# A change to a kernel

A Trainium2 kernel in raw Bass. Each change is traced through the code before it is run; then its result is given, and at the end why.

## The inputs

From the reference program:

~~~python
D_MODEL = 1024
BATCH = 1
SEQ = 512
DEPTH = 2
GRID_W = 64
CTX_LEN = 256
N_MIXERS = 4
MIX_CONV = 0
MIX_POOL = 1
MIX_MLA = 2
MIX_CHUNK = 3
BRANCH = D_MODEL
EPS = 1e-6
CONV_WIDTH = 31
POOL_WINDOWS = (2, 4, 8, 16)
POOL_GROUP = BRANCH // len(POOL_WINDOWS)
MLA_HEADS = D_MODEL // 128
MLA_NOPE = 128
MLA_ROPE = 64
MLA_V = 128
MLA_Q_RANK = 3 * D_MODEL // 8
MLA_KV_RANK = D_MODEL // 4
MLA_KVC = MLA_KV_RANK + MLA_ROPE
MLA_SCALE = (MLA_NOPE + MLA_ROPE) ** -0.5
ROPE_THETA = 10000.0
Q_BLOCK = 128
CHUNK = 128
CHUNK_GROUPS = 8
CHUNK_GC = BRANCH // CHUNK_GROUPS
N_MIXERS_2 = 2
FOURIER_GROUPS = 4
FOURIER_GROUP_DIM = D_MODEL // FOURIER_GROUPS
RET_HEADS = 4
RET_QK_DIM = D_MODEL // RET_HEADS
RET_V_DIM = 2 * RET_QK_DIM
RET_CHUNK = 128
ROPE_BASE = 10000.0
D_FF = -(-8 * D_MODEL // (3 * 256)) * 256
_drawn_inputs = setup_inputs
def setup_inputs(seed=0):
    out = dict(first_inputs(seed))
    for name, value in second_inputs(seed + 1).items():
        if name != "x":
            out[name + "_2"] = value
    return out
def setup_inputs(seed=0):
    import zlib
    import numpy as np
    out = dict(_drawn_inputs(seed))
    spreads = {}
    factors = {'norm_g': 3.66,
     'b_mod': 6.531,
     'cv_db': 8.0,
     'cv_ln_g': 8.0,
     'cv_ln_b': 24.666,
     'pl_scale': 6.11,
     'b_ada_2': 3.622,
     'norm_mix_g_2': 56.96,
     'norm_ffn_g_2': 7.585,
     'final_norm_g_2': 7.746,
     'b_ada_final_2': 4.284}
    for name, (base, spread) in spreads.items():
        noise = np.random.default_rng([zlib.crc32(name.encode()), seed]).standard_normal(out[name].shape)
        drawn = base * np.exp(spread * noise) if base else spread * noise
        out[name] = jnp.asarray(drawn.astype(out[name].dtype))
    for name, factor in factors.items():
        out[name] = (out[name] * factor).astype(out[name].dtype)
    return out
~~~

## The kernel

This version passes the check below. Parts that the changes do not touch are left out, as marked.

~~~python
from contextlib import ExitStack
import numpy as np
import concourse.bass as bass
from concourse import mybir
F32 = mybir.dt.float32
F32R = mybir.dt.float32r
ALU = mybir.AluOpType
ACT = mybir.ActivationFunctionType
P = 128
T = 512
D = 1024
DC = D // P
EPS = 1e-6
TAPS = 31
HALO = TAPS // 2
ROW = T + 2 * HALO
WINDOWS = (2, 4, 8, 16)
PAD = WINDOWS[-1] // 2
GROUPS = 4
GD = D // GROUPS
HEADS = 4
DK = D // HEADS
DV = 2 * DK
FF = -(-8 * D // (3 * 256)) * 256
FC = FF // P
PARTS = (8, 8, FC - 16)
SLOTS = 4
UNIT = 1024
POOLED = 4
EARLY_CHUNKS = 3
MOD_COLS = 20 * DC
MOD_GROUPS = MOD_COLS // 4
MOD_1 = 12
V_C = 0
V_BIAS = V_C + 2 * DC
V_GAIN = V_BIAS + MOD_COLS
V_DW = V_GAIN + 7 * DC
V_DB = V_DW + TAPS * DC
V_LNG = V_DB + DC
V_LNB = V_LNG + DC
V_POOL = V_LNB + DC
V_COLS = V_POOL + DC
DVE_CHUNKS = ((0,), (2, 3), (4, 5), (6, 7))
PE_TAPS = 18
TAPS_APART = 16
ACT_TAPS = 13
BUSY = {"std": 1, "last square": 1, "norm": 2, "conv": 6, "squares": 3, "layer norm": 4, "first norm": 4, "constants": 8}
SHIFT = [3 * DC * n for n in range(7)]
G_START = 4
FIRST_PLACES = 10
BY_VECTOR = 2
BY_POOL = 4
# ... lines 53 to 57 left out
def starts(parts):
    at, found = 0, {}
    for name, n in parts:
        found[name] = at
        at += n
    return found, at
# ... lines 64 to 71 left out
def both_ffn(layer, n_in, n_out):
    return [x for p, n in enumerate(PARTS)
            for x in ((f"in{layer}{p}", n_in(n)), (f"out{layer}{p}", n_out))]
U0, N_UNITS = starts(
    [("cv_ab", 16), ("cv_g", 8), ("cv_out", 8), ("pl_v", 8), ("pl_g", 8), ("pl_grp", 4), ("pl_out", 8),
     ("fr_2", 4), ("fr_out", 8)] + both_ffn(0, lambda n: 2 * n, 8)
    + head_order(lambda kind, h: (f"{kind}{h}", 0 if kind in ("sc", "av") else 4))
    + both_ffn(1, lambda n: 2 * n, 8))
R0, _ = starts(
    [("cv_ab", 16), ("cv_g", 8), ("cv_out", 8), ("pl_v", 8), ("pl_g", 8), ("pl_grp", 8), ("pl_out", 8),
     ("fr_1", 8), ("fr_2", 12), ("fr_out", 8)] + both_ffn(0, lambda n: 2 * n, 8)
    + head_order(lambda kind, h: (f"{kind}{h}", 8 if kind == "ro" else 4))
    + both_ffn(1, lambda n: 2 * n, 8))
assert all(v % SLOTS == 0 for v in (*U0.values(), *R0.values()))
UH, RH = U0["qk2"] - U0["qk1"], R0["qk2"] - R0["qk1"]
ffn_z = lambda layer: [(f"f{layer}{p}", n) for p, n in enumerate(PARTS)]
Z0, _ = starts(
    [("cv", 8), ("pv", 8), ("pg", 8), ("fr", 8)] + ffn_z(0) + [("qk0", 4), ("p0", 4)]
    + [x for h in range(1, HEADS) for x in ((f"q{h}", 2), (f"k{h}", 2), (f"y{h - 1}", 4), (f"p{h}", 4))]
    + [(f"y{HEADS - 1}", 4)] + ffn_z(1))
ZH = Z0["q2"] - Z0["q1"]
SH = {n: i + 1 for i, n in enumerate((2,))}
RB = {n: i + 2 for i, n in enumerate(n for n in SH if n != 2)}
ZR0, _ = starts(
    [("cv", 8), ("pv", 8), ("fr", 4), ("qk0", 4)]
    + [x for h in range(1, HEADS) for x in ((f"q{h}", 2), (f"k{h}", 2), (f"y{h - 1}", 4))]
    + [(f"y{HEADS - 1}", 4)])
ZRH = ZR0["q2"] - ZR0["q1"]
STATS = ["n0", "cv", "n1", "n2", "n3", "n4"] + [f"h{h}" for h in range(HEADS)] + ["n5", "n6"]
ST = {name: i for i, name in enumerate(STATS)}
AHEAD = ('n2',)
XA0 = {s: DC * i for i, s in enumerate(AHEAD)}
SS0, _ = starts([x for s in STATS if s not in ("n0", "cv") for x in (
    [(s, 3)] if s[0] == "h" else [(s, DC if s in AHEAD else DC - 1)])])
SQ0, _ = starts([(s, 4 if s[0] == "h" else DC + (s in ("n1", "n3", "n4", "n5", "n6"))) for s in STATS])
BY_HALVES = {s: i for i, s in enumerate(("n1", "n3", "n4", "n5", "n6"))}
FRONT, BACK = slice(0, T // 2), slice(T // 2, T)
SPREAD = {s: i for i, s in enumerate(s for s in STATS if s != "n2" and s[0] != "h")}
H0 = {n: DC * i for i, n in enumerate((0, 1, 3, 4, 5, 6))}
TW = T // 2 + 2
TAPS_FIRST = TAPS + 1 + 4 * TAPS
TAPS_LEFT = TAPS_FIRST + 2 * (TAPS - PE_TAPS)
def build_program(nc, t):
    with ExitStack() as ctx:
        sem = lambda name: ctx.enter_context(nc.semaphore(name))
        sb = lambda name, shape, dt=F32: ctx.enter_context(nc.sbuf_tensor(name, shape, dt))
        w_raw = sb("w_raw", [P, SLOTS, UNIT])
        w_hi = sb("w_hi", [P, SLOTS, UNIT], F32R)
        w_lo = sb("w_lo", [P, SLOTS, UNIT], F32R)
        x = sb("x", [P, DC, T])
        h_hi = sb("h_hi", [P, DC, T], F32R)
        h_lo = sb("h_lo", [P, DC, T], F32R)
        f_hi = sb("f_hi", [P, 8, T], F32R)
        sq = sb("sq", [P, T])
        ssum = sb("ssum", [P, T])
        diag = sb("diag", [P, T])
        rb = sb("rb", [P, T])
# ... lines 129 to 135 left out
        mod = sb("mod", [P, MOD_COLS])
        aff = sb("aff", [P, DC])
        stdev = sb("stdev", [P, 4])
        dg_rest = sb("dg_rest", [P, 2, (PE_TAPS - TAPS_APART) * P])
# ... lines 140 to 146 left out
        def phase(*parts, above=8 * T):
            with ExitStack() as s:
                if above:
                    s.enter_context(nc.sbuf_tensor(f"above_{parts[0][0]}", [P, above], F32))
                return [s.enter_context(nc.sbuf_tensor(n, shape, dt)) for n, shape, dt in parts]
        f_lo, = phase(("f_lo", [P, 8, T], F32R), above=0)
        cv_dg, = phase(("cv_dg", [P, 2, TAPS_APART, P], F32), above=0)
        mods_ring, = phase(("mods_ring", [P, SLOTS, UNIT], F32))
        _, cv_y, cv_acc, cv_g = phase(
            ("under_cv", [P, SLOTS * UNIT], F32), ("cv_y", [P, DC * ROW], F32),
            ("cv_acc", [P, DC, T], F32), ("cv_g", [P, DC, T], F32))
        _, m_buf, z_buf, s_buf, pl_v, pl_s, pl_cnt, pl_g = phase(
            ("under_pl", [P, SLOTS * UNIT], F32),
            ("m_buf", [P, 2, T], F32), ("z_buf", [P, 2, T], F32), ("s_buf", [P, 2, T], F32),
            ("pl_v", [P, POOLED, T + 2 * PAD], F32), ("pl_s", [P, 2, T + 2 * PAD], F32),
            ("pl_cnt", [P, len(WINDOWS), T], F32), ("pl_g", [P, DC, T], F32))
# ... lines 163 to 169 left out
        _, _, fr_hi, fr_lo, ab_hi, ab_lo = phase(
            ("under_fr", [P, SLOTS * UNIT], F32), ("beside_fr", [P, 6 * T], F32),
            ("fr_hi", [P, 2, GD], F32R), ("fr_lo", [P, 2, GD], F32R),
            ("ab_hi", [P, 4, D], F32R), ("ab_lo", [P, 4, D], F32R))
        yh, sg, _, rot, mask, qk_hi, qk_lo, v_hi, v_lo = phase(
            ("yh", [P, 4, T], F32), ("sg", [P, 4, T], F32), ("beside_ret", [P, 4 * T], F32),
            ("rot", [P, 2, T], F32), ("mask", [P, T + 3 * P], F32),
            ("qk_hi", [P, 4, T], F32R), ("qk_lo", [P, 4, T], F32R),
            ("v_hi", [P, 4, DV], F32R), ("v_lo", [P, 4, DV], F32R))
        table = lambda b: b[:].rearrange("p (s c) n -> p s (c n)", s=SLOTS)[:, :, 0:2 * TW]
        tab_hi, tab_lo = table(h_hi), table(h_lo)
        ps = lambda name: ctx.enter_context(nc.psum_tensor(name, [P, T], F32))
        bank = [ps(f"bank{b}") for b in range(SLOTS)]
        ps_stat, ps_bc = ps("ps_stat"), ps("ps_bc")
        fr_bank = bank + [ps_bc, ps_stat] + bank[2:]
        c_all = ctx.enter_context(nc.psum_tensor("c_all", [P, 2 * T], F32))
        v_mean = mtmp
        pool_z = (ps_bc, ps_stat)
        head_sq = (sq[:], c_all[:, 0:T], c_all[:, T:2 * T], c_all[:, 0:T])
        turned = (m_buf[:, 0, :], ps_stat[:], m_buf[:, 1, :], c_all[:, 0:T])
        raw_in = [sem(f"raw_in{s}") for s in range(SLOTS)]
        mods_in = [sem(f"mods_in{s}") for s in range(SLOTS)]
# ... lines 192 to 196 left out
        lo_done = sem("lo_done")
        unit_used = sem("unit_used")
        tile_done = sem("tile_done")
        left = [sem(f"left_bank{b}") for b in range(SLOTS)]
# ... lines 201 to 206 left out
        mod_step = sem("mod_step")
        sq_ready, sum_step, sq_used = sem("sq_ready"), sem("sum_step"), sem("sq_used")
# ... lines 209 to 213 left out
        stat_done, std_ready, rstd_ready, bc_done, mean_done, centered, scaled = (
            sem(n) for n in ("stat_done", "std_ready", "rstd_ready", "bc_done", "mean_done", "centered", "scaled"))
        m_ready, hh_ready, hl_ready = sem("m_ready"), sem("hh_ready"), sem("hl_ready")
# ... lines 217 to 222 left out
        out_by_vector = sem("out_by_vector")
        x_front, bc_front, bc_back, m_front = sem("x_front"), sem("bc_front"), sem("bc_back"), sem("m_front")
        aff_ready, xa_hi, xa_lo, xa_used = sem("aff_ready"), sem("xa_hi"), sem("xa_lo"), sem("xa_used")
        sh_hi, sh_lo, sh_done, sh_copied, sh_ready = (
            sem(n) for n in ("sh_hi", "sh_lo", "sh_done", "sh_copied", "sh_ready"))
        def wait_unit(eng, name, n, i=0, per=SLOTS):
            eng.wait_ge(unit_used, per * i + (U0[name] + n + 1))
        def wait_left(eng, name, n, i=0, per=SLOTS):
            eng.wait_ge(left[n % SLOTS], (per // SLOTS) * i + ((R0[name] + n) // SLOTS + 1))
# ... lines 232 to 235 left out
        def _(sp):
# ... lines 237 to 346 left out
            four(f"g{HEADS - 1}", t["ret"], 16 * (HEADS - 1) + 8)
            for n in (HEADS - 2, HEADS - 1):
                four(f"ro{n}", t["ret"], 16 * n + 12)
            ffn(1, g)
            for c, done, n in ((0, out_ready, 1), (1, out_ready, 2), (6, out_ready, 3), (3, out_by_vector, 1),
                               (2, out_ready, 4), (7, out_ready, 5), (5, out_ready, 6), (4, out_by_vector, 2)):
                sp.wait_ge(done, n)
                sp.dma_start(t["y_t"][:, c, :], x[:, c, :]).then_inc(y_out, 16)
            sp.wait_ge(y_out, 16 * DC)
        @block.gpsimd
        def _(pool):
# ... lines 358 to 366 left out
            def lo_part(u, s):
                pool.wait_ge(hi_done, u + 1)
                pool.tensor_tensor(w_lo[:, s, :], w_raw[:, s, :], w_hi[:, s, :].bitcast(F32),
                                   ALU.subtract).then_inc(lo_done, 1)
            for u in range(SLOTS):
                lo_part(u, u)
            pool.wait_ge(rb_ready, 1)
            for c in range(BY_VECTOR, DC):
# ... lines 375 to 432 left out
            with pool.Fori(0, (N_UNITS - first) // SLOTS) as i:
                for s in range(SLOTS):
                    lo_part(SLOTS * i + (first + s), s)
            pool.wait_ge(rb_ready, 2)
            for c in (6, 7):
                pool.tensor_tensor(x[:, c, :], x[:, c, :], rb[:], ALU.mult).then_inc(xr_ready, 1)
        @block.scalar
        def _(act):
# ... lines 441 to 461 left out
            def std(stat, n):
                act.wait_ge(stat_done, stat + 1)
                act.wait_ge(const_ready, 1)
                act.activation(stdev[:], ps_stat[:, 0:4], ACT.Sqrt, bias=eps[:], scale=1.0 / n).then_inc(std_ready, 1)
            def norm(n):
                shift = mod[:, SHIFT[n]:SHIFT[n] + 1]
                act.wait_ge(m_front, BY_HALVES[f"n{n}"] + 1)
                act.activation(h_hi[:, 0, FRONT], m_buf[:, 0, FRONT], ACT.Identity, bias=shift)
                act.wait_ge(m_ready, H0[n] + 1)
                act.activation(h_hi[:, 0, BACK], m_buf[:, 0, BACK], ACT.Identity, bias=shift).then_inc(hh_ready, 1)
                for c in range(1, DC):
                    act.wait_ge(m_ready, H0[n] + c + 1)
                    act.activation(h_hi[:, c, :], m_buf[:, c % 2, :], ACT.Identity,
                                   bias=mod[:, SHIFT[n] + c:SHIFT[n] + c + 1]).then_inc(hh_ready, 1)
            def hi(dst, q):
                act.activation(dst, z_buf[:, q, :], ACT.Copy).then_inc(zh_ready, 1)
# ... lines 478 to 683 left out
                            hi(at(f_hi, 2 * i + q), q)
                            refill(name, 2 * q + 1, i)
                    out(f"out{layer}{p}", stat if p == len(PARTS) - 1 else None)
            ffn(0, "n4")
            std(ST["n4"], D)
            norm(4)
            def v_and_scores(h, n, first_refill):
# ... lines 691 to 772 left out
                if j % 2:
                    refill(name, j // 2)
            std(ST["n5"], D)
            norm(5)
            ffn(1, "n6")
            std(ST["n6"], D)
            act.wait_ge(m_front, BY_HALVES["n6"] + 1)
            act.activation(rb[:, FRONT], ps_stat[:, BACK], ACT.Copy)
            act.wait_ge(m_ready, H0[6] + 1)
# ... lines 782 to 788 left out
        def _(v):
            steps = {"mod": 0}
            def add_bias(a, n):
                v.wait_ge(msum_copied, -(-(a + n) // 4) - G_START)
                v.tensor_tensor(mod[:, a:a + n], mraw[:, a:a + n], vec[:, V_BIAS + a:V_BIAS + a + n],
                                ALU.add).then_inc(mod_step, 1)
                steps["mod"] += 1
# ... lines 796 to 825 left out
            def inverse(stat):
                v.wait_ge(std_ready, stat + 1)
                v.reciprocal(rstd[:], stdev[:]).then_inc(rstd_ready, 1)
            def norm(n, stat):
                inverse(stat)
                v.wait_ge(aff_ready, n)
                v.wait_ge(bc_front, BY_HALVES[f"n{n}"] + 1)
                v.scalar_tensor_tensor(m_buf[:, 0, FRONT], x[:, 0, FRONT], aff[:, 0:1], ps_stat[:, BACK],
                                       ALU.mult, ALU.mult).then_inc(m_front, 1)
                v.wait_ge(bc_back, BY_HALVES[f"n{n}"] + 1)
                v.scalar_tensor_tensor(m_buf[:, 0, BACK], x[:, 0, BACK], aff[:, 0:1], bank[3][:, BACK],
                                       ALU.mult, ALU.mult).then_inc(m_ready, 1)
                v.wait_ge(bc_done, SPREAD[STATS[stat]] + 1)
                for c in range(DC + 1):
                    if 0 < c < DC:
                        if c >= 2:
                            v.wait_ge(hl_ready, H0[n] + c - 1)
                        v.scalar_tensor_tensor(m_buf[:, c % 2, :], x[:, c, :], aff[:, c:c + 1], ps_bc[:],
                                               ALU.mult, ALU.mult).then_inc(m_ready, 1)
                    if c:
                        v.wait_ge(hh_ready, H0[n] + c)
                        v.scalar_tensor_tensor(h_lo[:, c - 1, :], m_buf[:, (c - 1) % 2, :],
                                               mod[:, SHIFT[n] + c - 1:SHIFT[n] + c],
                                               h_hi[:, c - 1, :].bitcast(F32), ALU.add,
                                               ALU.subtract).then_inc(hl_ready, 1)
# ... lines 851 to 1138 left out
                        sum_mods(g)
                        out(f"out{layer}{p}", n, stat_of, g=g + 1, blocks=(0, SLOTS, 0, SLOTS if p == 0 else 0))
                        g += 3 if p == 0 else 2
            ffn(0, 3, "n4", g)
            norm(4, ST["n4"])
            add_bias(SHIFT[4] + 2 * DC, DC)
            SSH = SS0["h1"] - SS0["h0"]
# ... lines 1146 to 1251 left out
            head_result(0, h, v_hi, v_lo, adds={0: 2, 2: 3})
            head_add(0, h - 1, (4, 5, 6, 7))
            out(f"ro{h}", 4, "n5", per_unit=2)
            norm(5, ST["n5"])
            ffn(1, 5, "n6")
            shift = lambda c: mod[:, SHIFT[6] + c:SHIFT[6] + c + 1]
            inverse(ST["n6"])
            v.wait_ge(aff_ready, 6)
# ... lines 1260 to 1269 left out
                    v.tensor_scalar(x[:, c, :], x[:, c, :], shift(c), None, ALU.add).then_inc(out_by_vector, 1)
        @block.tensor
        def _(pe):
            def three(out, w_h, w_l, m_h, m_l, start, stop):
                pe.matmul(out, w_h, m_h, start=start, stop=False)
                pe.matmul(out, w_h, m_l, start=False, stop=False)
                return pe.matmul(out, w_l, m_h, start=False, stop=stop)
            def bank_ready(name, n, i=0, per=SLOTS):
                before = (R0[name] + n) // SLOTS
                if not isinstance(i, int) or before:
# ... lines 1280 to 1355 left out
            def out(name, a_hi, a_lo, ready, together=SLOTS):
                four_tiles(name, 0, a_hi, a_lo, ready=ready, together=together)
                four_tiles(name, SLOTS, a_hi, a_lo)
# ... lines 1359 to 1520 left out
                    four_tiles(f"out{layer}{p}", 0, f_hi, f_lo, chunks, ready=z_part(f"f{layer}{p}"),
                               together=2)
                    four_tiles(f"out{layer}{p}", SLOTS, f_hi, f_lo, chunks)
            ffn(0, 3)
            stat("n4")
            spread_by_halves(ST["n4"])
            SSH = SS0["h1"] - SS0["h0"]
# ... lines 1528 to 1658 left out
                    project_unit(0, h, u, v_hi, v_lo, (1,))
            stat("n5")
            spread_by_halves(ST["n5"])
            ffn(1, 5)
            stat("n6")
            spread_by_halves(ST["n6"])
TD_HEAD = 8 + 3 * GROUPS
def tiles_of(w):
    k, n = w.shape
    return w.reshape(k // P, P, n // P, P).transpose(2, 1, 0, 3).reshape(n // P, P, k)
def columns(v):
    return v.reshape(-1, P).T
def layout(a):
# ... lines 1672 to 1703 left out
        w = a["w_ffn_out_2"][layer]
        out[f"ff_out{layer}"] = np.concatenate([tiles_of(w[:8 * P]), tiles_of(w[8 * P:16 * P])])
        out[f"ff_tail{layer}"] = tiles_of(w[16 * P:])
    w_in, w_out = a["w_ret_in_2"][0], a["w_ret_out_2"][0]
    ret = []
    for h in range(HEADS):
        q, k = (tiles_of(w_in[:, o + h * DK:o + (h + 1) * DK]) for o in (0, HEADS * DK))
# ... lines 1711 to 1732 left out
    half = DK // 2
# ... lines 1734 to 1741 left out
def kernel(**inputs):
# ... lines 1743 to 1747 left out
    t = {n: nc.dram_tensor(n + "_in", v.shape, F32, kind="ExternalInput").ap() for n, v in arrays.items()}
    t["y_t"] = nc.dram_tensor("y_t", (P, DC, T), F32, kind="ExternalOutput").ap()
# ... lines 1750 to 1753 left out
~~~

## The check

Each version is built for the chip and then run in the instruction-level simulator with its race detector on. The run must end, and the outputs must be finite and agree with the reference within bounds. A version can fail by a data race, a semaphore race, a deadlock, NaN or inf, wrong values, a read of memory that it has not written, or a refusal by the build. The simulator fills memory that was never written with NaN and refuses most reads of bytes that still belong to an earlier tile. The race detector takes semaphore waits and drains, with what follows from them, as order. Queue order serves between TensorE's matmuls and transposes, except in the row-tile case below; on another engine it does not order a compute instruction's write after an earlier compute instruction's read, whatever the distance. It also counts as data races, when nothing orders them, two engines on one PSUM bank and 32-partition quadrant, reads included; two matmuls from different row tiles of one tiling mode into one bank and quadrant; and two Pool instructions in which different Q7 cores both read or both write the same 16 partitions, the cores being counted from each operand's start partition. A wait on an engine's compute instruction covers its earlier compute instructions. Most reads of SBUF or PSUM bytes last written under another tensor's name are refused, padding included.

## Change 1, to the kernel above

~~~diff
--- before.py
+++ after.py
@@ -24,6 +24,9 @@
 FF = -(-8 * D // (3 * 256)) * 256
 FC = FF // P
 PARTS = (8, 8, FC - 16)
+H = T // 2
+BLOCKS = 7
+LEFT_A11, LEFT_S3, LEFT_S1, LEFT_A12, LEFT_S2, LEFT_A22, LEFT_S4 = range(BLOCKS)
 SLOTS = 4
 UNIT = 1024
 POOLED = 4
@@ -76,20 +79,23 @@
     [("cv_ab", 16), ("cv_g", 8), ("cv_out", 8), ("pl_v", 8), ("pl_g", 8), ("pl_grp", 4), ("pl_out", 8),
      ("fr_2", 4), ("fr_out", 8)] + both_ffn(0, lambda n: 2 * n, 8)
     + head_order(lambda kind, h: (f"{kind}{h}", 0 if kind in ("sc", "av") else 4))
-    + both_ffn(1, lambda n: 2 * n, 8))
+    + [("in10", 4)])
 R0, _ = starts(
     [("cv_ab", 16), ("cv_g", 8), ("cv_out", 8), ("pl_v", 8), ("pl_g", 8), ("pl_grp", 8), ("pl_out", 8),
      ("fr_1", 8), ("fr_2", 12), ("fr_out", 8)] + both_ffn(0, lambda n: 2 * n, 8)
     + head_order(lambda kind, h: (f"{kind}{h}", 8 if kind == "ro" else 4))
-    + both_ffn(1, lambda n: 2 * n, 8))
+    + [("in10", 4)])
 assert all(v % SLOTS == 0 for v in (*U0.values(), *R0.values()))
 UH, RH = U0["qk2"] - U0["qk1"], R0["qk2"] - R0["qk1"]
 ffn_z = lambda layer: [(f"f{layer}{p}", n) for p, n in enumerate(PARTS)]
 Z0, _ = starts(
     [("cv", 8), ("pv", 8), ("pg", 8), ("fr", 8)] + ffn_z(0) + [("qk0", 4), ("p0", 4)]
     + [x for h in range(1, HEADS) for x in ((f"q{h}", 2), (f"k{h}", 2), (f"y{h - 1}", 4), (f"p{h}", 4))]
-    + [(f"y{HEADS - 1}", 4)] + ffn_z(1))
+    + [(f"y{HEADS - 1}", 4)])
 ZH = Z0["q2"] - Z0["q1"]
+PAIRS = [x for p, n in enumerate(PARTS)
+         for x in ([("in", p, c) for c in range(0 if p else 2, n)] + [("out", p, m) for m in range(0, DC, 2)])]
+half_width = lambda q: PARTS[PAIRS[q][1]] // 2 * P if PAIRS[q][0] == "out" else 4 * P
 SH = {n: i + 1 for i, n in enumerate((2,))}
 RB = {n: i + 2 for i, n in enumerate(n for n in SH if n != 2)}
 ZR0, _ = starts(
@@ -119,6 +125,9 @@
         w_hi = sb("w_hi", [P, SLOTS, UNIT], F32R)
         w_lo = sb("w_lo", [P, SLOTS, UNIT], F32R)
         x = sb("x", [P, DC, T])
+        with nc.sbuf_tensor("over_h_hi", [P, DC, T], F32) as over_h_hi:
+            with nc.sbuf_tensor("over_h_lo", [P, DC, T], F32) as over_h_lo:
+                pass
         h_hi = sb("h_hi", [P, DC, T], F32R)
         h_lo = sb("h_lo", [P, DC, T], F32R)
         f_hi = sb("f_hi", [P, 8, T], F32R)
@@ -176,6 +185,12 @@
             ("rot", [P, 2, T], F32), ("mask", [P, T + 3 * P], F32),
             ("qk_hi", [P, 4, T], F32R), ("qk_lo", [P, 4, T], F32R),
             ("v_hi", [P, 4, DV], F32R), ("v_lo", [P, 4, DV], F32R))
+        ht_hi, ht_lo, ft_hi, ft_lo = phase(
+            ("ht_hi", [P, DC, T], F32R), ("ht_lo", [P, DC, T], F32R),
+            ("ft_hi", [P, 8, T], F32R), ("ft_lo", [P, 8, T], F32R))
+        _, h_raw, _, g_raw = phase(
+            ("under_h_raw", [P, 2, DC * T], F32), ("h_raw", [P, DC, T], F32),
+            ("under_g_raw", [P, 6, T], F32), ("g_raw", [P, 2, T], F32))
         table = lambda b: b[:].rearrange("p (s c) n -> p s (c n)", s=SLOTS)[:, :, 0:2 * TW]
         tab_hi, tab_lo = table(h_hi), table(h_lo)
         ps = lambda name: ctx.enter_context(nc.psum_tensor(name, [P, T], F32))
@@ -185,6 +200,18 @@
         c_all = ctx.enter_context(nc.psum_tensor("c_all", [P, 2 * T], F32))
         v_mean = mtmp
         pool_z = (ps_bc, ps_stat)
+        p1, p5, u2, t7 = (over_h_hi[:, 2 * n, H:] for n in range(4))
+        c11, c12, c21, c22 = (over_h_lo[:, 2 * n, H:] for n in range(4))
+        s1_of = lambda q: w_raw[:, 2 * (q % 2) + 1, 0:half_width(q)]
+        s2_sum, s3_sum, s4_sum = rb, diag, dg_rest[:].rearrange("p q n -> p (q n)")
+        z_pair = (sq, ssum)
+        t_sums = c_all
+        def left_raw(q, j):
+            h, even, odd = half_width(q), 2 * (q % 2), 2 * (q % 2) + 1
+            return (w_raw[:, even, 0:h], s3_sum[:, 0:h], s1_of(q), w_raw[:, even, h:2 * h], s2_sum[:, 0:h],
+                    w_raw[:, odd, h:2 * h], s4_sum[:, 0:h])[j]
+        def left_block(w, q, j):
+            return w[:, j // 2, (j % 2) * T:(j % 2) * T + half_width(q)]
         head_sq = (sq[:], c_all[:, 0:T], c_all[:, T:2 * T], c_all[:, 0:T])
         turned = (m_buf[:, 0, :], ps_stat[:], m_buf[:, 1, :], c_all[:, 0:T])
         raw_in = [sem(f"raw_in{s}") for s in range(SLOTS)]
@@ -223,6 +250,11 @@
         out_by_vector = sem("out_by_vector")
         x_front, bc_front, bc_back, m_front = sem("x_front"), sem("bc_front"), sem("bc_back"), sem("m_front")
         aff_ready, xa_hi, xa_lo, xa_used = sem("aff_ready"), sem("xa_hi"), sem("xa_lo"), sem("xa_used")
+        s_sum, s_hi, s_lo, half_done = sem("s_sum"), sem("s_hi"), sem("s_lo"), sem("half_done")
+        copied, combined, gated = sem("copied"), sem("combined"), sem("gated")
+        z_made, t_sum, ft_hi_done, ft_lo_done = sem("z_made"), sem("t_sum"), sem("ft_hi_done"), sem("ft_lo_done")
+        ht_sum, ht_hi_done, ht_lo_done = sem("ht_sum"), sem("ht_hi_done"), sem("ht_lo_done")
+        std_silu, x_part = sem("std_silu"), sem("x_part")
         sh_hi, sh_lo, sh_done, sh_copied, sh_ready = (
             sem(n) for n in ("sh_hi", "sh_lo", "sh_done", "sh_copied", "sh_ready"))
         def wait_unit(eng, name, n, i=0, per=SLOTS):
@@ -347,7 +379,18 @@
             four(f"g{HEADS - 1}", t["ret"], 16 * (HEADS - 1) + 8)
             for n in (HEADS - 2, HEADS - 1):
                 four(f"ro{n}", t["ret"], 16 * n + 12)
-            ffn(1, g)
+            four("in10", t["ff_in1"], 0)
+            for q, (kind, p, n) in enumerate(PAIRS):
+                for s in (2 * (q % 2), 2 * (q % 2) + 1):
+                    if q < 2:
+                        sp.wait_ge(lo_done, U0["in10"] + s + 1)
+                    else:
+                        sp.wait_ge(s_lo, BLOCKS * (q - 1))
+                    if kind == "in":
+                        src = t["ff_in1"][2 * (sum(PARTS[:p]) + n) + s % 2]
+                    else:
+                        src = t["ff_out1"][8 * p + n + s % 2] if p < 2 else t["ff_tail1"][n + s % 2]
+                    sp.dma_start(w_raw[:, s, 0:2 * half_width(q)], src).then_inc(raw_in[s], 16)
             for c, done, n in ((0, out_ready, 1), (1, out_ready, 2), (6, out_ready, 3), (3, out_by_vector, 1),
                                (2, out_ready, 4), (7, out_ready, 5), (5, out_ready, 6), (4, out_by_vector, 2)):
                 sp.wait_ge(done, n)
@@ -368,6 +411,11 @@
                 pool.wait_ge(hi_done, u + 1)
                 pool.tensor_tensor(w_lo[:, s, :], w_raw[:, s, :], w_hi[:, s, :].bitcast(F32),
                                    ALU.subtract).then_inc(lo_done, 1)
+            def half_lo_parts(q):
+                for j in range(BLOCKS):
+                    pool.wait_ge(s_hi, BLOCKS * q + j + 1)
+                    pool.tensor_tensor(left_block(w_lo, q, j), left_raw(q, j), left_block(w_hi, q, j).bitcast(F32),
+                                       ALU.subtract).then_inc(s_lo, 1)
             for u in range(SLOTS):
                 lo_part(u, u)
             pool.wait_ge(rb_ready, 1)
@@ -433,6 +481,28 @@
             with pool.Fori(0, (N_UNITS - first) // SLOTS) as i:
                 for s in range(SLOTS):
                     lo_part(SLOTS * i + (first + s), s)
+            for q in range(2):
+                for s in (2 * q, 2 * q + 1):
+                    pool.wait_ge(raw_in[s], 16 * (N_UNITS // SLOTS + 1))
+                a11, a12, a22 = left_raw(q, LEFT_A11), left_raw(q, LEFT_A12), left_raw(q, LEFT_A22)
+                s1, n = s1_of(q), 4 * q
+                if q:
+                    pool.wait_ge(s_lo, LEFT_S3 + 1)
+                pool.tensor_tensor(s3_sum[:], a11, s1, ALU.subtract).then_inc(s_sum, 1)
+                pool.wait_ge(s_sum, n + 1)
+                pool.tensor_tensor(s1, s1, a22, ALU.add).then_inc(s_sum, 1)
+                pool.wait_ge(s_sum, n + 2)
+                if q:
+                    pool.wait_ge(s_lo, LEFT_S2 + 1)
+                pool.tensor_tensor(s2_sum[:], s1, a11, ALU.subtract).then_inc(s_sum, 1)
+                pool.wait_ge(s_sum, n + 3)
+                if q:
+                    pool.wait_ge(s_lo, LEFT_S4 + 1)
+                pool.tensor_tensor(s4_sum, a12, s2_sum[:], ALU.subtract).then_inc(s_sum, 1)
+                if q == 0:
+                    half_lo_parts(0)
+            for q in range(1, len(PAIRS)):
+                half_lo_parts(q)
             pool.wait_ge(rb_ready, 2)
             for c in (6, 7):
                 pool.tensor_tensor(x[:, c, :], x[:, c, :], rb[:], ALU.mult).then_inc(xr_ready, 1)
@@ -463,15 +533,16 @@
                 act.wait_ge(stat_done, stat + 1)
                 act.wait_ge(const_ready, 1)
                 act.activation(stdev[:], ps_stat[:, 0:4], ACT.Sqrt, bias=eps[:], scale=1.0 / n).then_inc(std_ready, 1)
-            def norm(n):
+            def norm(n, scaled=None):
                 shift = mod[:, SHIFT[n]:SHIFT[n] + 1]
+                at_chunk = lambda c: m_buf[:, c % 2, :] if scaled is None else scaled[:, c, :]
                 act.wait_ge(m_front, BY_HALVES[f"n{n}"] + 1)
-                act.activation(h_hi[:, 0, FRONT], m_buf[:, 0, FRONT], ACT.Identity, bias=shift)
+                act.activation(h_hi[:, 0, FRONT], at_chunk(0)[:, FRONT], ACT.Identity, bias=shift)
                 act.wait_ge(m_ready, H0[n] + 1)
-                act.activation(h_hi[:, 0, BACK], m_buf[:, 0, BACK], ACT.Identity, bias=shift).then_inc(hh_ready, 1)
+                act.activation(h_hi[:, 0, BACK], at_chunk(0)[:, BACK], ACT.Identity, bias=shift).then_inc(hh_ready, 1)
                 for c in range(1, DC):
                     act.wait_ge(m_ready, H0[n] + c + 1)
-                    act.activation(h_hi[:, c, :], m_buf[:, c % 2, :], ACT.Identity,
+                    act.activation(h_hi[:, c, :], at_chunk(c), ACT.Identity,
                                    bias=mod[:, SHIFT[n] + c:SHIFT[n] + c + 1]).then_inc(hh_ready, 1)
             def hi(dst, q):
                 act.activation(dst, z_buf[:, q, :], ACT.Copy).then_inc(zh_ready, 1)
@@ -684,6 +755,102 @@
                             hi(at(f_hi, 2 * i + q), q)
                             refill(name, 2 * q + 1, i)
                     out(f"out{layer}{p}", stat if p == len(PARTS) - 1 else None)
+            def half_hi(q, j):
+                if q >= len(PAIRS):
+                    return
+                if j in (LEFT_A11, LEFT_A12, LEFT_A22):
+                    act.wait_ge(raw_in[2 * (q % 2) + (j == LEFT_A22)], 16 * (N_UNITS // SLOTS + q // 2 + 1))
+                else:
+                    act.wait_ge(s_sum, 4 * q + 1 + (LEFT_S3, LEFT_S1, LEFT_S2, LEFT_S4).index(j))
+                if q:
+                    act.wait_ge(half_done, BLOCKS * (q - 1) + j + 1)
+                else:
+                    wait_unit(act, "in10", j // 2)
+                act.activation(left_block(w_hi, q, j), left_raw(q, j), ACT.Copy).then_inc(s_hi, 1)
+            def copy_half(q, j, b, to, read_by):
+                act.wait_ge(half_done, BLOCKS * q + j + 1)
+                if q:
+                    act.wait_ge(combined, 5 * (q - 1) + read_by)
+                act.activation(to, bank[b][:, 0:H], ACT.Copy).then_inc(copied, 1)
+            def chunk_hi(c):
+                act.wait_ge(z_made, c + 1)
+                k = c % 8
+                cols = slice(0, T) if c % 2 else FRONT
+                act.activation(f_hi[:, k, cols], z_pair[c % 2][:, cols], ACT.Copy).then_inc(ft_hi_done, 1)
+            def sums_hi(c):
+                k = (c - 1) % 8
+                act.wait_ge(t_sum, 2 * (c + 1))
+                act.activation(ft_hi[:, k:k + 2, :].rearrange("p a n -> p (a n)"), t_sums[:],
+                               ACT.Copy).then_inc(ft_hi_done, 1)
+            def last_ffn(stat):
+                everywhere = slice(0, None, 2), slice(1, None, 2)
+                def ht_part(n, chunks, cols):
+                    act.wait_ge(ht_sum, n)
+                    act.activation(ht_hi[:, chunks, cols], h_raw[:, chunks, cols], ACT.Copy).then_inc(ht_hi_done, 1)
+                even, odd = everywhere
+                ht_part(1, even, FRONT)
+                ht_part(5, even, BACK)
+                def std_gate(n):
+                    wait_unit(act, "in10", 2 * n)
+                    act.activation(g_raw[:, n, :], bank[2 * n][:], ACT.Silu).then_inc(left[2 * n], 1)
+                std_gate(0)
+                half_hi(0, 0)
+                half_hi(0, 1)
+                half_hi(0, 2)
+                half_hi(0, 3)
+                ht_part(9, odd, BACK)
+                chunk_hi(0)
+                std_gate(1)
+                half_hi(0, 4)
+                half_hi(0, 5)
+                ht_part(13, odd, FRONT)
+                half_hi(0, 6)
+                late = None
+                for q, (kind, p, n) in enumerate(PAIRS):
+                    c = sum(PARTS[:p]) + n - 1 if kind == "in" else sum(PARTS[:p + 1]) - 1 if n == 0 else None
+                    if c is not None and kind == "out":
+                        chunk_hi(c)
+                    copy_half(q, LEFT_A11, 0, p1, 2)
+                    half_hi(q + 1, 0)
+                    if c is not None and kind == "out":
+                        sums_hi(c)
+                    elif c is not None and (n or p == 0):
+                        chunk_hi(c)
+                    half_hi(q + 1, 1)
+                    if c is not None and kind == "in" and n and n % 2 == 0:
+                        sums_hi(c)
+                    copy_half(q, LEFT_S1, 3, p5, 1)
+                    half_hi(q + 1, 2)
+                    half_hi(q + 1, 3)
+                    copy_half(q, LEFT_S2, 0, u2, 5)
+                    half_hi(q + 1, 4)
+                    if kind == "in":
+                        act.wait_ge(combined, 5 * q + 3)
+                        act.activation(c22, c22, ACT.Silu).then_inc(gated, 1)
+                        act.wait_ge(combined, 5 * q + 4)
+                        act.activation(c21, c21, ACT.Silu).then_inc(gated, 1)
+                    half_hi(q + 1, 5)
+                    half_hi(q + 1, 6)
+                    if kind == "out" and p == len(PARTS) - 1:
+                        m = 4 * (4 * p + n // 2)
+                        if n == 0:
+                            load_table(ACT.Sqrt)
+                        if n < DC - 2:
+                            act.wait_ge(x_part, m + 3)
+                            square(stat, n, x[:, n + 1, :])
+                            act.wait_ge(x_part, m + 4)
+                            square(stat, n + 1, x[:, n, :])
+                        else:
+                            act.wait_ge(sum_step, SS0[stat] + n)
+                            act.wait_ge(x_part, m + 1)
+                            act.activation(sq[:, FRONT], x[:, n, FRONT], ACT.Square)
+                            act.wait_ge(x_part, m + 2)
+                            act.activation(sq[:, BACK], x[:, n + 1, BACK], ACT.Square).then_inc(sq_ready, 1)
+                            act.wait_ge(sum_step, SS0[stat] + n + 1)
+                            act.wait_ge(x_part, m + 3)
+                            act.activation(sq[:, FRONT], x[:, n + 1, FRONT], ACT.Square).then_inc(sq_ready, 1)
+                            act.wait_ge(x_part, m + 4)
+                            act.activation(sq[:, BACK], x[:, n, BACK], ACT.Square).then_inc(sq_ready, 1)
             ffn(0, "n4")
             std(ST["n4"], D)
             norm(4)
@@ -773,8 +940,8 @@
                 if j % 2:
                     refill(name, j // 2)
             std(ST["n5"], D)
-            norm(5)
-            ffn(1, "n6")
+            norm(5, h_raw)
+            last_ffn("n6")
             std(ST["n6"], D)
             act.wait_ge(m_front, BY_HALVES["n6"] + 1)
             act.activation(rb[:, FRONT], ps_stat[:, BACK], ACT.Copy)
@@ -826,25 +993,26 @@
             def inverse(stat):
                 v.wait_ge(std_ready, stat + 1)
                 v.reciprocal(rstd[:], stdev[:]).then_inc(rstd_ready, 1)
-            def norm(n, stat):
+            def norm(n, stat, scaled=None):
+                at_chunk = lambda c: m_buf[:, c % 2, :] if scaled is None else scaled[:, c, :]
                 inverse(stat)
                 v.wait_ge(aff_ready, n)
                 v.wait_ge(bc_front, BY_HALVES[f"n{n}"] + 1)
-                v.scalar_tensor_tensor(m_buf[:, 0, FRONT], x[:, 0, FRONT], aff[:, 0:1], ps_stat[:, BACK],
+                v.scalar_tensor_tensor(at_chunk(0)[:, FRONT], x[:, 0, FRONT], aff[:, 0:1], ps_stat[:, BACK],
                                        ALU.mult, ALU.mult).then_inc(m_front, 1)
                 v.wait_ge(bc_back, BY_HALVES[f"n{n}"] + 1)
-                v.scalar_tensor_tensor(m_buf[:, 0, BACK], x[:, 0, BACK], aff[:, 0:1], bank[3][:, BACK],
+                v.scalar_tensor_tensor(at_chunk(0)[:, BACK], x[:, 0, BACK], aff[:, 0:1], bank[3][:, BACK],
                                        ALU.mult, ALU.mult).then_inc(m_ready, 1)
                 v.wait_ge(bc_done, SPREAD[STATS[stat]] + 1)
                 for c in range(DC + 1):
                     if 0 < c < DC:
-                        if c >= 2:
+                        if c >= 2 and scaled is None:
                             v.wait_ge(hl_ready, H0[n] + c - 1)
-                        v.scalar_tensor_tensor(m_buf[:, c % 2, :], x[:, c, :], aff[:, c:c + 1], ps_bc[:],
+                        v.scalar_tensor_tensor(at_chunk(c), x[:, c, :], aff[:, c:c + 1], ps_bc[:],
                                                ALU.mult, ALU.mult).then_inc(m_ready, 1)
                     if c:
                         v.wait_ge(hh_ready, H0[n] + c)
-                        v.scalar_tensor_tensor(h_lo[:, c - 1, :], m_buf[:, (c - 1) % 2, :],
+                        v.scalar_tensor_tensor(h_lo[:, c - 1, :], at_chunk(c - 1),
                                                mod[:, SHIFT[n] + c - 1:SHIFT[n] + c],
                                                h_hi[:, c - 1, :].bitcast(F32), ALU.add,
                                                ALU.subtract).then_inc(hl_ready, 1)
@@ -1139,6 +1307,155 @@
                         sum_mods(g)
                         out(f"out{layer}{p}", n, stat_of, g=g + 1, blocks=(0, SLOTS, 0, SLOTS if p == 0 else 0))
                         g += 3 if p == 0 else 2
+            def left_sums(q, which):
+                if q < 2 or q >= len(PAIRS):
+                    return
+                a11, a12, a22 = left_raw(q, LEFT_A11), left_raw(q, LEFT_A12), left_raw(q, LEFT_A22)
+                s1, h, n = s1_of(q), half_width(q), 4 * q
+                before = BLOCKS * (q - 1)
+                if which == 0:
+                    for s in (2 * (q % 2), 2 * (q % 2) + 1):
+                        v.wait_ge(raw_in[s], 16 * (N_UNITS // SLOTS + q // 2 + 1))
+                    v.wait_ge(s_lo, before + LEFT_S3 + 1)
+                    v.tensor_tensor(s3_sum[:, 0:h], a11, s1, ALU.subtract).then_inc(s_sum, 1)
+                    v.wait_ge(s_sum, n + 1)
+                    v.tensor_tensor(s1, s1, a22, ALU.add).then_inc(s_sum, 1)
+                else:
+                    v.wait_ge(s_sum, n + 2)
+                    v.wait_ge(s_lo, before + LEFT_S2 + 1)
+                    v.tensor_tensor(s2_sum[:, 0:h], s1, a11, ALU.subtract).then_inc(s_sum, 1)
+                    v.wait_ge(s_sum, n + 3)
+                    v.wait_ge(s_lo, before + LEFT_S4 + 1)
+                    v.tensor_tensor(s4_sum[:, 0:h], a12, s2_sum[:, 0:h], ALU.subtract).then_inc(s_sum, 1)
+            def chunk_lo(c):
+                k = c % 8
+                cols = slice(0, T) if c % 2 else FRONT
+                v.wait_ge(ft_hi_done, 3 * (c // 2) + c % 2 + 1)
+                v.tensor_tensor(f_lo[:, k, cols], z_pair[c % 2][:, cols], f_hi[:, k, cols].bitcast(F32),
+                                ALU.subtract).then_inc(ft_lo_done, 1)
+            def chunk_sums(c):
+                n = 2 * (c - 1)
+                b11, b12, b21, b22 = (z[:, cols] for z in z_pair for cols in (FRONT, BACK))
+                t1, t3, t4, t2 = (t_sums[:, i * H:(i + 1) * H] for i in range(4))
+                v.wait_ge(z_made, c + 1)
+                if c > 1:
+                    v.wait_ge(ft_lo_done, 3 * (c // 2))
+                v.tensor_tensor(t1, b12, b11, ALU.subtract).then_inc(t_sum, 1)
+                v.tensor_tensor(t3, b22, b12, ALU.subtract).then_inc(t_sum, 1)
+                v.wait_ge(t_sum, n + 1)
+                v.tensor_tensor(t2, b22, t1, ALU.subtract).then_inc(t_sum, 1)
+                v.wait_ge(t_sum, n + 3)
+                v.tensor_tensor(t4, b21, t2, ALU.subtract).then_inc(t_sum, 1)
+            def sums_lo(c):
+                k = (c - 1) % 8
+                rows = lambda b: b[:, k:k + 2, :].rearrange("p a n -> p (a n)")
+                v.wait_ge(ft_hi_done, 3 * (c // 2 + 1))
+                v.tensor_tensor(rows(ft_lo), t_sums[:], rows(ft_hi).bitcast(F32), ALU.subtract).then_inc(ft_lo_done, 1)
+            def last_ffn(n5, stat):
+                even, odd = slice(0, None, 2), slice(1, None, 2)
+                shift = lambda c: mod[:, SHIFT[n5] + c:SHIFT[n5] + c + 1]
+                v.wait_ge(hl_ready, H0[n5] + DC)
+                v.wait_ge(m_ready, H0[n5] + DC)
+                v.tensor_tensor(aff[:, 0:DC // 2], mod[:, SHIFT[n5] + 1:SHIFT[n5] + DC:2], mod[:, SHIFT[n5]:SHIFT[n5] + DC:2],
+                                ALU.subtract).then_inc(mod_step, 1)
+                steps["mod"] += 1
+                def ht_part(n, chunks, cols):
+                    v.wait_ge(ht_hi_done, n)
+                    v.tensor_tensor(ht_lo[:, chunks, cols], h_raw[:, chunks, cols], ht_hi[:, chunks, cols].bitcast(F32),
+                                    ALU.subtract).then_inc(ht_lo_done, 1)
+                def std_up(c):
+                    wait_unit(v, "in10", 2 * c + 1)
+                    wait_left(v, "in10", 2 * c)
+                    v.tensor_tensor(z_pair[c][:], bank[2 * c + 1][:], g_raw[:, c, :], ALU.mult).then_inc(z_made, 1)
+                v.tensor_tensor(h_raw[:, even, FRONT], h_raw[:, even, BACK], h_raw[:, even, FRONT],
+                                ALU.subtract).then_inc(ht_sum, 1)
+                v.wait_ge(mod_step, steps["mod"])
+                v.wait_ge(ht_sum, 1)
+                for j in range(0, DC, 2):
+                    v.scalar_tensor_tensor(h_raw[:, j, BACK], h_raw[:, j + 1, BACK], aff[:, j // 2:j // 2 + 1],
+                                           h_raw[:, j, BACK], ALU.add, ALU.subtract).then_inc(ht_sum, 1)
+                ht_part(1, even, FRONT)
+                ht_part(2, even, BACK)
+                v.wait_ge(ht_sum, 5)
+                for j in range(0, DC, 2):
+                    v.scalar_tensor_tensor(h_raw[:, j + 1, BACK], h_raw[:, j + 1, BACK], shift(j + 1),
+                                           h_raw[:, j, FRONT], ALU.add, ALU.subtract).then_inc(ht_sum, 1)
+                std_up(0)
+                v.wait_ge(ht_sum, 9)
+                for j in range(0, DC, 2):
+                    v.scalar_tensor_tensor(h_raw[:, j + 1, FRONT], h_raw[:, j + 1, FRONT], shift(j + 1),
+                                           h_raw[:, j + 1, BACK], ALU.add, ALU.subtract).then_inc(ht_sum, 1)
+                ht_part(3, odd, BACK)
+                ht_part(4, odd, FRONT)
+                chunk_lo(0)
+                std_up(1)
+                chunk_sums(1)
+                chunk_lo(1)
+                sums_lo(1)
+                for q, (kind, p, n) in enumerate(PAIRS):
+                    half = lambda j: v.wait_ge(half_done, BLOCKS * q + j + 1)
+                    done = lambda i: v.wait_ge(combined, 5 * q + i)
+                    half(LEFT_S1)
+                    v.wait_ge(copied, 3 * q + 2)
+                    if q:
+                        v.wait_ge(combined, 5 * (q - 1) + 3)
+                    v.tensor_tensor(t7, bank[2][:, 0:H], p5, ALU.add).then_inc(combined, 1)
+                    def update(c, cols, value):
+                        v.scalar_tensor_tensor(x[:, c, cols], value, gate(n5, c), x[:, c, cols], ALU.mult,
+                                               ALU.add).then_inc(x_part, 1)
+                    half(LEFT_A12)
+                    if q and PAIRS[q - 1][0] == "in":
+                        v.wait_ge(z_made, sum(PARTS[:PAIRS[q - 1][1]]) + PAIRS[q - 1][2] + 1)
+                    elif q:
+                        v.wait_ge(x_part, 4 * sum(k == "out" for k, _, _ in PAIRS[:q]))
+                    v.tensor_tensor(c11, bank[1][:, 0:H], p1, ALU.add).then_inc(combined, 1)
+                    if kind == "out":
+                        done(2)
+                        update(n, FRONT, c11)
+                    half(LEFT_S2)
+                    v.wait_ge(copied, 3 * q + 3)
+                    done(1)
+                    v.tensor_tensor(c22, bank[0][:, 0:H], t7, ALU.add).then_inc(combined, 1)
+                    if kind == "out":
+                        done(3)
+                        update(n + 1, BACK, c22)
+                    half(LEFT_A22)
+                    v.tensor_tensor(c21, bank[2][:, 0:H], u2, ALU.add).then_inc(combined, 1)
+                    if kind == "out":
+                        done(4)
+                        update(n + 1, FRONT, c21)
+                    early = kind == "in" and n < PARTS[p] - 1 or kind == "out" and n < DC - 2
+                    if early:
+                        left_sums(q + 2, 0)
+                    half(LEFT_S4)
+                    v.tensor_tensor(c12, bank[3][:, 0:H], u2, ALU.add).then_inc(combined, 1)
+                    done(5)
+                    if kind == "in":
+                        c = sum(PARTS[:p]) + n
+                        z = z_pair[c % 2]
+                        if c % 2 == 0:
+                            v.wait_ge(ft_lo_done, 3 * (c // 2))
+                        v.wait_ge(gated, 2 * (sum(k == "in" for k, _, _ in PAIRS[:q])) + 2)
+                        v.tensor_tensor(z[:, FRONT], c11, c21, ALU.mult)
+                        v.tensor_tensor(z[:, BACK], c12, c22, ALU.mult).then_inc(z_made, 1)
+                        if c % 2:
+                            chunk_lo(c - 1)
+                            chunk_sums(c)
+                            chunk_lo(c)
+                            sums_lo(c)
+                    else:
+                        update(n, BACK, c12)
+                        if p == len(PARTS) - 1:
+                            if n == DC - 4:
+                                prepare(int(stat[1]))
+                            if n < DC - 2:
+                                add_square(stat, n)
+                                add_square(stat, n + 1)
+                            else:
+                                add_square(stat, n)
+                    if not early:
+                        left_sums(q + 2, 0)
+                    left_sums(q + 2, 1)
             ffn(0, 3, "n4", g)
             norm(4, ST["n4"])
             add_bias(SHIFT[4] + 2 * DC, DC)
@@ -1252,8 +1569,8 @@
             head_result(0, h, v_hi, v_lo, adds={0: 2, 2: 3})
             head_add(0, h - 1, (4, 5, 6, 7))
             out(f"ro{h}", 4, "n5", per_unit=2)
-            norm(5, ST["n5"])
-            ffn(1, 5, "n6")
+            norm(5, ST["n5"], h_raw)
+            last_ffn(5, "n6")
             shift = lambda c: mod[:, SHIFT[6] + c:SHIFT[6] + c + 1]
             inverse(ST["n6"])
             v.wait_ge(aff_ready, 6)
@@ -1270,10 +1587,10 @@
                     v.tensor_scalar(x[:, c, :], x[:, c, :], shift(c), None, ALU.add).then_inc(out_by_vector, 1)
         @block.tensor
         def _(pe):
-            def three(out, w_h, w_l, m_h, m_l, start, stop):
-                pe.matmul(out, w_h, m_h, start=start, stop=False)
-                pe.matmul(out, w_h, m_l, start=False, stop=False)
-                return pe.matmul(out, w_l, m_h, start=False, stop=stop)
+            def three(out, w_h, w_l, m_h, m_l, start, stop, onto=False):
+                pe.matmul(out, w_h, m_h, start=start, stop=False, skip_group_check=onto)
+                pe.matmul(out, w_h, m_l, start=False, stop=False, skip_group_check=onto)
+                return pe.matmul(out, w_l, m_h, start=False, stop=stop, skip_group_check=onto)
             def bank_ready(name, n, i=0, per=SLOTS):
                 before = (R0[name] + n) // SLOTS
                 if not isinstance(i, int) or before:
@@ -1521,6 +1838,60 @@
                     four_tiles(f"out{layer}{p}", 0, f_hi, f_lo, chunks, ready=z_part(f"f{layer}{p}"),
                                together=2)
                     four_tiles(f"out{layer}{p}", SLOTS, f_hi, f_lo, chunks)
+            HALF = ((0, LEFT_A11), (2, LEFT_S3), (3, LEFT_S1), (1, LEFT_A12), (0, LEFT_S2), (2, LEFT_A22), (3, LEFT_S4))
+            ALONE = (LEFT_A11, LEFT_S3, LEFT_S1, LEFT_A12)
+            def right(j, k, std, sums):
+                return {LEFT_A11: std[:, 2 * k, FRONT], LEFT_S3: sums[:, 2 * k, BACK], LEFT_S1: sums[:, 2 * k, FRONT],
+                        LEFT_A12: std[:, 2 * k + 1, FRONT], LEFT_S2: sums[:, 2 * k + 1, BACK],
+                        LEFT_A22: sums[:, 2 * k + 1, FRONT], LEFT_S4: std[:, 2 * k + 1, BACK]}[j]
+            def half_shares(q, j, chunks, of):
+                std_hi, std_lo, sums_hi, sums_lo = of
+                n = half_width(q) // P
+                for k in chunks:
+                    w = slice(k * P, (k + 1) * P)
+                    last = three(bank[HALF[j][0]][:, 0:H], left_block(w_hi, q, j)[:, w], left_block(w_lo, q, j)[:, w],
+                                 right(j, k, std_hi, sums_hi), right(j, k, std_lo, sums_lo),
+                                 j in ALONE and k == 0, k == n - 1, onto=j not in ALONE)
+                return last
+            def half_bank_free(q, j):
+                if j == LEFT_S2:
+                    pe.wait_ge(copied, 3 * q + 1)
+                elif j == LEFT_A22:
+                    pe.wait_ge(combined, 5 * q + 1)
+                elif j == LEFT_S4:
+                    pe.wait_ge(copied, 3 * q + 2)
+                elif q == 0:
+                    b = HALF[j][0]
+                    if b % 2:
+                        pe.wait_ge(z_made, b // 2 + 1)
+                    else:
+                        pe.wait_ge(left[b], R0["in10"] // SLOTS + 1)
+                else:
+                    pe.wait_ge(combined, 5 * (q - 1) + {LEFT_A11: 3, LEFT_S3: 4, LEFT_S1: 5, LEFT_A12: 2}[j])
+            def half_product(q, j, of):
+                pe.wait_ge(s_lo, BLOCKS * q + j + 1)
+                half_bank_free(q, j)
+                half_shares(q, j, range(half_width(q) // P), of).then_inc(half_done, 1)
+            def last_ffn(n5):
+                four_tiles("in10", 0, h_hi, h_lo, ready=h_part(n5))
+                h_of, f_of = (h_hi, h_lo, ht_hi, ht_lo), (f_hi, f_lo, ft_hi, ft_lo)
+                for q, (kind, p, n) in enumerate(PAIRS):
+                    last_chunk = half_width(q) // P - 1
+                    if kind == "out" and n == 0:
+                        pe.wait_ge(ft_lo_done, 3 * (sum(PARTS[:p + 1]) // 2 - 1))
+                        for j in ALONE:
+                            pe.wait_ge(s_lo, BLOCKS * q + j + 1)
+                            half_bank_free(q, j)
+                            half_shares(q, j, range(last_chunk), f_of)
+                        pe.wait_ge(ft_lo_done, 3 * (sum(PARTS[:p + 1]) // 2))
+                        for j in ALONE:
+                            half_shares(q, j, (last_chunk,), f_of).then_inc(half_done, 1)
+                    for j in range(BLOCKS):
+                        if kind == "out" and n == 0 and j in ALONE:
+                            continue
+                        if q == 0 and j in (LEFT_S3, LEFT_S1, LEFT_S2, LEFT_A22):
+                            pe.wait_ge(ht_lo_done, {LEFT_S3: 2, LEFT_S1: 1, LEFT_S2: 3, LEFT_A22: 4}[j])
+                        half_product(q, j, h_of if kind == "in" else f_of)
             ffn(0, 3)
             stat("n4")
             spread_by_halves(ST["n4"])
@@ -1659,7 +2030,7 @@
                     project_unit(0, h, u, v_hi, v_lo, (1,))
             stat("n5")
             spread_by_halves(ST["n5"])
-            ffn(1, 5)
+            last_ffn(5)
             stat("n6")
             spread_by_halves(ST["n6"])
 TD_HEAD = 8 + 3 * GROUPS
@@ -1704,6 +2075,11 @@
         w = a["w_ffn_out_2"][layer]
         out[f"ff_out{layer}"] = np.concatenate([tiles_of(w[:8 * P]), tiles_of(w[8 * P:16 * P])])
         out[f"ff_tail{layer}"] = tiles_of(w[16 * P:])
+    evens_first = lambda w: w.reshape(len(w), P, -1, 2, P).transpose(0, 1, 3, 2, 4).reshape(w.shape)
+    up_gate = out["ff_in1"][4:].reshape(FC - 2, 2, P, D)[:, ::-1].reshape(-1, P, D)
+    out["ff_in1"] = np.concatenate([out["ff_in1"][:4], evens_first(up_gate)])
+    for name in ("ff_out1", "ff_tail1"):
+        out[name] = evens_first(out[name])
     w_in, w_out = a["w_ret_in_2"][0], a["w_ret_out_2"][0]
     ret = []
     for h in range(HEADS):
~~~

### Trace

1. The hunks in order.
 - Constants: `BLOCKS = 7`, block names, `H = 256`. `U0`/`R0` end at `("in10", 4)`. `PAIRS` and `half_width` are new.
 - `over_h_hi`, `over_h_lo` are opened and closed before `h_hi`, `h_lo`. New phases: `ht_hi/ht_lo/ft_hi/ft_lo`, and `h_raw`, `g_raw`. Aliases: `p1..t7`, `c11..c22`, `s2_sum = rb`, `s3_sum = diag`, `s4_sum = dg_rest`, `z_pair = (sq, ssum)`, `t_sums = c_all`.
 - New semaphores: `s_sum … x_part`.
 - Sync: one pair of tiles per `q` into `w_raw` slots 0,1 or 2,3. Pool: left sums for q = 0, 1, and `half_lo_parts`.
 - Scalar: `norm(5, h_raw)`, `half_hi`, `copy_half`, `chunk_hi`, `sums_hi`, `last_ffn`. Vector: `left_sums`, `chunk_lo`, `chunk_sums`, `sums_lo`, `last_ffn`. Tensor: half products on banks 0-3, `last_ffn`. Layout: evens first, up before gate.

2. Sizes. FF = 2816, FC = 22, `PARTS = (8, 8, 6)`. `PAIRS` for p = 0: `in` n = 2..7 is q = 0..5; `out` n = 0,2,4,6 is q = 6..9. `half_width` is 512, and 384 for the tail's out. Widths fit `UNIT` = 1024.

3. Is the algebra right? The left sums are S3 = A11−A21, S1 = A21+A22, S2 = S1−A11, S4 = A12−S2. The right sums are t1 = b12−b11, t3 = b22−b12, t2 = b22−t1, t4 = b21−t2, the last being the negative of the usual one. `t_sums` holds t1, t3, t4, t2, and `right` picks `sums[2k, BACK]` = t3 for S3, `sums[2k+1, FRONT]` = t4 for A22, and t2 for S2. Bank 0 gathers P1+P6, bank 2 gathers P7 and then the A22 product, bank 3 gathers P5+P3. c11 = P2+P1, c22 = U2+P7+P5, c21 = bank 2 + U2, c12 = bank 3 + U2. All agree. `[:, ::-1]` puts up in the even slot, so `Silu` on c21, c22 acts on the gate. The sums are right.

4. Does accumulation onto a closed group hold? `j in ALONE and k == 0` starts; S2, A22 and S4 do not. By the Trainium skill's PSUM page a matmul without `first_mm` adds where the bit is set; P1, P7 and P5 set exactly columns 0:H of the same bank. It adds.

5. PSUM bank order. S2 on bank 0 waits `copied` 3q+1 (p1 copied). A22 on bank 2 waits `combined` 5q+1 (t7 read). S4 on bank 3 waits `copied` 3q+2. The next A11 waits 5q+3, which follows `v.wait_ge(copied, 3 * q + 3)`, so both the u2 copy and the c22 read are over. S3, S1 and A12 wait 4, 5 and 2. For q = 0, banks 1 and 3 wait `z_made` 1 and 2, banks 0 and 2 wait `left`. No open conflict. Vector operands: each new `tensor_tensor` has one PSUM input at most (t2 reads t1 and SBUF b22), which is legal.

6. Memory reuse. `h_raw` is at 24T..32T of the region, the same bytes as `ft_hi`; `g_raw` at 38T..40T is `ft_lo` chunks 6, 7. The first `ft_hi` write, `sums_hi(1)`, waits `t_sum` 4, which Vector raises after `ht_part(4, odd, FRONT)`; Scalar's reads gave `ht_hi_done`, awaited there. `ft_lo` rows 6, 7 come after `std_up(1)` by way of `z_made` and `ft_hi_done`. `p1..c22` use even chunks' BACK of `h_hi/h_lo`, which `right` never reads; PE's in10 reads precede `half_done` 1. Closed.
 `diag` as `s3_sum`: whether anything reads it around n5 is in left-out lines, so no claim is made.

7. Prologue. `ht_sum` runs 1, 5, 9, 13, matching Scalar's `ht_part(1)`, `(5)`, `(9)`, `(13)`. `std_up(0)` follows the 9 and precedes the last loop; `chunk_hi(0)` needs `z_made` 1, present. `chunk_lo(0)` needs `ft_hi_done` 1, given before `std_gate(1)`. The prologue proceeds.

8. Middle trip, q = 2 (`in`, n = 4, c = 3). Vector ended q = 1 at `chunk_lo(3)`, needing `ft_hi_done` 5. Scalar at q = 2: `copy_half(2, A11)` needs `half_done` 15; PE's A11 for q = 2 needs `combined` 5·1+3 = 8, already made. Then `half_hi(3, 0)`, `chunk_hi(3)`, `half_hi(3, 1)` on `s_sum` 13, raised by the early `left_sums(3, 0)` at q = 1, then `sums_hi(3)` makes `ft_hi_done` 6. Vector's `sums_lo(3)` passes. The `in` pairs flow because their products read `h_of` and do not depend on the new sums.

9. Boundary, q = 6 (`out`, p = 0, n = 0). Scalar's c = 7. Counts before it: `chunk_hi` 0..6 gives 7 and `sums_hi` 1, 3, 5 gives 3, so `ft_hi_done` = 10. Scalar runs
 `chunk_hi(c)` → 11, then `copy_half(q, LEFT_A11, 0, p1, 2)`, and only after that and `half_hi(q + 1, 0)` comes `sums_hi(c)`, which would give 12.
 `copy_half` begins with `act.wait_ge(half_done, BLOCKS * q + j + 1)`, that is 43.

10. Can PE raise `half_done` to 43? After q = 0..5 it stands at 42. At q = 6 PE takes the branch `kind == "out" and n == 0`: it waits `ft_lo_done` 3·(4−1) = 9, issues the ALONE shares for `range(last_chunk)` with no increment, then
 `pe.wait_ge(ft_lo_done, 3 * (sum(PARTS[:p + 1]) // 2))`, 12, and only afterwards `half_shares(q, j, (last_chunk,), f_of).then_inc(half_done, 1)`.
 So 43 needs `ft_lo_done` 12.

11. Can `ft_lo_done` reach 12? Vector gives chunk_lo 0..7 (8) and sums_lo 1, 3, 5, 7 (4). The twelfth is `sums_lo(7)`, which waits `ft_hi_done` 3·(7//2+1) = 12. The twelfth of those is `sums_hi(7)`, behind `copy_half(6, A11)` on Scalar. The circle is Scalar on `half_done` 43, PE on `ft_lo_done` 12, Vector on `ft_hi_done` 12. Is there another source for any of the three? `half_done` is raised only in `half_product` and that branch; `ft_lo_done` only by `chunk_lo` and `sums_lo`; `ft_hi_done` only by `chunk_hi` and `sums_hi`. None. Each engine's queue is in order, so none can pass its wait.

12. Remaining places, briefly. Sync and Pool: the DMA for q waits `s_lo` 7(q−1), freeing q−2's slots; `left_block` overwrites wait `half_done` of q−1. `s_sum` passes from Pool to Vector at q = 2 through `s_lo` 9, which Pool raises after its last sum. `left_sums(7, 0)` at q = 5 is not early and sits behind `sums_lo(7)`, so it is stuck too. `stat` squares and `add_square` are partly left out and are not reached.

13. Weighing. Banks, aliases, algebra and semaphore counts close on the printed lines. The three-engine circle at the first `out` pair is there on every schedule and needs no unseen line. The run is expected to stop at q = 6 with Scalar, PE and Vector waiting on each other.

Verdict before the run: it deadlocks (chance of passing: 3 in 100).

### Result

The version deadlocked.

~~~text
DeadlockException: Deadlock detected!
simulate(): machine quiescent with 42 timeline(s) still parked — deadlock:
  core 0 I-1212: parked on SemWait { wait: SyncWait { sync_type: semaphore, id: 197, ant_name: Some("s_lo"), wait_mode: sem_ge_imm, wait_value: Some(56), wait_reg: None }, receive_overhead_ns: 0 }
  core 0 I-13723: parked on SemWait { wait: SyncWait { sync_type: semaphore, id: 205, ant_name: Some("ft_lo_done"), wait_mode: sem_ge_imm, wait_value: Some(12), wait_reg: None }, receive_overhead_ns: 29 }
  core 0 I-1708: parked on SemWait { wait: SyncWait { sync_type: semaphore, id: 196, ant_name: Some("s_hi"), wait_mode: sem_ge_imm, wait_value: Some(50), wait_reg: None }, receive_overhead_ns: 35 }
~~~

## Trying a fix

Steps 9 to 11 found this fault. The printed `ft_lo_done` 12 is PE's wait at q = 6. Pool's `s_hi` 50 is q = 7, j = 0, behind Scalar's `copy_half`; `s_lo` 56 is Sync's wait at q = 9. `sums_hi(c)` must precede `copy_half`.

~~~diff
--- before.py
+++ after.py
@@ -811,9 +811,8 @@
                     if c is not None and kind == "out":
                         chunk_hi(c)
+                        sums_hi(c)
                     copy_half(q, LEFT_A11, 0, p1, 2)
                     half_hi(q + 1, 0)
-                    if c is not None and kind == "out":
-                        sums_hi(c)
-                    elif c is not None and (n or p == 0):
+                    if c is not None and kind == "in" and (n or p == 0):
                         chunk_hi(c)
                     half_hi(q + 1, 1)
~~~

At q = 6 `sums_hi(7)` needs only `t_sum` 16, which Vector raises in `chunk_sums(7)` after `chunk_hi(6)`. It makes `ft_hi_done` 12, then `ft_lo_done` 12 and `half_done` 43 follow. The same holds for chunks 15 and 21, and no count changes. The rows of `ft_hi` are free by earlier `half_done` waits. The remaining risk is a hidden fault: the reuse of `diag` and `rb`, or the final squares, which rest partly on left-out lines. Chance of passing: 77 in 100.

The patched version read memory that it had not written, or went out of bounds.

~~~text
RuntimeError: Attempt to read data for sbuf tensor mod (id: 26) accessed memory that's uninitialized
~~~

### A second try, on top of the first

The first fault is gone: the deadlock text has given way to a read of unwritten `mod`, which that fault hid. The last FFN's earlier `mod` reads use the shift columns from `SHIFT[5]`, which `norm(5, h_raw)` reads too. The first new read past the deadlock is `gate(n5, c)` in `update` at q = 6, likely columns 136 to 143, the place that `add_bias(SHIFT[4] + 2 * DC, DC)` implies for n = 4. No printed call adds the bias for n = 5. The change replaced Vector's `ffn(1, 5, "n6")` by `last_ffn`, so the call was likely in the left-out part of `ffn`. A repair must write these columns before q = 6. `prepare(6)` and the tail read columns 144 to 159; one call from 136, 24 wide, supplies them too. At the head of `last_ffn` the existing `mod_step` wait covers it.

~~~diff
--- before.py
+++ after.py
@@ -1354,4 +1354,5 @@
                 even, odd = slice(0, None, 2), slice(1, None, 2)
                 shift = lambda c: mod[:, SHIFT[n5] + c:SHIFT[n5] + c + 1]
+                add_bias(SHIFT[n5] + 2 * DC, 3 * DC)
                 v.wait_ge(hl_ready, H0[n5] + DC)
                 v.wait_ge(m_ready, H0[n5] + DC)
~~~

The call writes columns 136 to 159 and raises `steps["mod"]` with `mod_step`, so the wait before the `ht_sum` loops orders it before every `update`. It needs `msum_copied` 36, likely reached in the first FFN. If `prepare` adds the last 16 columns again, the values are equal and the writes are ordered. The risks are another omitted duty of `ffn`, a race over `diag` or `rb`, and the unseen final squares. Chance of passing: 66 in 100.

The patched version passed the check.

The pass confirms both repairs together: the circle is gone and `mod` is written before it is read; the patched version was not run on a chip. The patch cures both faults and keeps the half products. The second try guessed at left-out lines: that `ffn` held the bias call, and that `prepare(6)` reads its part of columns 144 to 159. No run shows that these 16 further columns are needed.

## Why change 1 failed

The first rule comes from the code: where several queues wait, and each wait can be satisfied only by an instruction that stands behind another of these waits in its queue, none of them ever clears. Before the change no right-hand sums existed, and in the printed end of Scalar's old `ffn` the `hi` calls stood ahead of `out(...)`.

A chip would hang on the circle too: the Trainium skill's hang page names unsatisfiable semaphore waits as a cause, and its TensorE page makes the ScalarE and VectorE queues strict FIFO.

The second rule is the check's: a version can fail by a read of memory that it has not written. A helper that is replaced takes its side duties with it, here a bias add that the old `ffn` call likely made. The gate columns are written now by the `add_bias` call at the head of `last_ffn`, and the wait on `mod_step` orders that write before every `update`.

The trace in hindsight. The forecast of a deadlock was right, and steps 9 to 11 decided it; their numbers recount: `ft_hi_done` 10 before q = 6, then 11; `half_done` 42 against 43; `ft_lo_done` 9, then 12. An omission remained: no step asked who adds the bias to the gate columns that `update` uses through `gate(n5, c)`, once `ffn(1, 5, "n6")` is gone. The deadlock hid that fault, and the run of the first try showed it as an unwritten read of `mod`. The definition of `gate` and most of `ffn` are left out, so which columns were missing is inferred. Step 6 left the readers of `diag` near n5 open, and the deadlock stopped the run before the later `out` pairs. The patched version passed with both in it.

To carry over. When a product is split so that its completion increment waits for a last operand chunk, check that each engine preparing that chunk does so before its own wait on that completion. Check this for every such product, and above all at the first pair where the input kind changes. When a helper is replaced, list what else it wrote, and check that each later read still has its writer.
